# Two transformer layers with differential and stick-breaking attention over prompt and cache

A Trainium2 kernel in raw Bass, and a series of changes to it. Each change is traced through the code, then its result is given.

Each layer runs as a series of phases, and each phase has its own buffers, semaphores and a block with one instruction stream for each engine it uses. `phase_samples` handles `DEC_BATCH` = 8 samples with two attention kinds each, `a` = 0 and `a` = 1, so item `b * 2 + a` counts 16 items. SP loads keys and values and stores results, TensorE transposes and multiplies, ScalarE evaluates exponentials and sigmoids, and VectorE does maxima, scans, scaling and the last copy into `o_st`. Item 0 and the start of the second item are unrolled, a `Fori` loop on each of these four engines covers samples 1 to 7, and the end of the last item follows the loop. Absolute semaphore counts, computed from the item number, order the engines and the transfers.

## The inputs

The reference program's inputs, by name, type and shape:

~~~text
x_prompt: float32 [1, 1024, 1024]
x_sample: float32 [8, 16, 1024]
cache_da_k: float32 [2, 8, 2048, 4, 128]
cache_da_v: float32 [2, 8, 2048, 4, 128]
cache_sb_k: float32 [2, 8, 2048, 8, 64]
cache_sb_v: float32 [2, 8, 2048, 8, 64]
norm_w: float32 [2, 1024]
w_in: float32 [2, 1024, 6144]
lambda_qk: float32 [2, 4, 64]
subln_w: float32 [2, 128]
w_proj_da: float32 [2, 512, 1024]
w_proj_sb: float32 [2, 512, 1024]
w_out: float32 [2, 1024, 1024]
final_norm_w: float32 [1024]
~~~

## The kernel

This version passes the check below. Parts that the changes do not touch are left out, as marked.

~~~python
import math
from contextlib import ExitStack
import numpy as np
import concourse.bass as bass
from concourse import mybir
F32 = mybir.dt.float32
F32R = mybir.dt.float32r
ACT = mybir.ActivationFunctionType
ALU = mybir.AluOpType
AX = mybir.AxisListType
P = 128
DEPTH, D_MODEL = 2, 1024
SEQ, DEC_BATCH, DEC_SEQ, PAST_LEN = 1024, 8, 16, 2048
CHUNK, HEAD_DIM, WIDTH = 64, 64, 512
EPS = 1e-6
SCALE = HEAD_DIM ** -0.5
NEG = -1e30
NT = (SEQ + DEC_BATCH * DEC_SEQ) // P
NP_T = SEQ // P
KC = D_MODEL // P
NC = WIDTH // P
BLK = 512
NBLK = 12
PAIRS = NBLK // 2
GROUPS = 2 * NT
RING = 6
KT = PAST_LEN // P
KEYS = PAST_LEN + DEC_SEQ
PIECE = 4
NPIECE = KT // PIECE
ORDER = ["q_da", "k_da", "v_da", "v_sb", "q_sb", "k_sb", "g_da", "g_sb", "ga0", "ga1", "gb0", "gb1"]
COLS = {"q_da": 0, "k_da": 1, "v_da": 2, "g_da": 3, "q_sb": 4, "k_sb": 5, "v_sb": 6, "g_sb": 7,
        "ga0": 8, "ga1": 9, "gb0": 10, "gb1": 11}
def open_scope(nc):
    scope = ExitStack()
    sbuf = lambda name, shape, dt=F32: scope.enter_context(nc.sbuf_tensor(name, shape, dt))
    psum = lambda name, shape: scope.enter_context(nc.psum_tensor(name, shape, F32))
    return scope, sbuf, psum
# ... lines 39 to 43 left out
def start_phase(nc, round0):
    for sem, value in round0:
        nc.gpsimd.sem_inc(sem, value)
    nc.all_engine_barrier()
class Steps:
    def __init__(self, eng, sem, base=0):
        self.eng, self.sem, self.base, self.n = eng, sem, base, 0
    def __call__(self, ins):
        self.n += 1
        ins.then_inc(self.sem, 1)
        self.eng.wait_ge(self.sem, self.base + self.n)
def phase_project(nc, l, dram, const):
    scope, sbuf, psum = open_scope(nc)
    with scope:
# ... lines 58 to 61 left out
        S = {n: scope.enter_context(nc.semaphore("A_" + n)) for n in names}
# ... lines 63 to 83 left out
        HALF = KC // 2
        with nc.Block() as block:
            @block.sync
            def _(sp):
                def load_w(blk, first):
                    for half in range(2):
                        if not first:
                            sp.wait_ge(S["w_lo_done"], 2 * blk + half - 1)
                        sp.dma_start(w_raw[:, half, :], dram["w_in"][l, blk, half]).then_inc(w_sems[half], 16)
                def store(pair, i):
                    sp.wait_ge(S["psum_free"], pair * GROUPS + i + 1)
# ... lines 95 to 126 left out
            def _(pe):
# ... lines 128 to 136 left out
                def product(base, i, t, b, first_pair):
                    if not (first_pair and i < RING):
                        pe.wait_ge(S["psum_free"], base + i - RING + 1)
                    n = 0
# ... lines 141 to 162 left out
            def _(act):
# ... lines 164 to 176 left out
                def split_hi(blk, uses):
                    if uses is not None:
                        act.wait_ge(S["mm_done"], uses)
                    for half in range(2):
# ... lines 181 to 184 left out
                def blk_buf(blk):
                    return buf[0]
# ... lines 187 to 228 left out
            def _(dve):
# ... lines 230 to 276 left out
                LAG = RING - 1
# ... lines 278 to 317 left out
def phase_prompt(nc, l, dram, const):
    scope, sbuf, psum = open_scope(nc)
    with scope:
        kinds = ["q_da", "k_da", "v_da", "q_sb", "k_sb", "v_sb"]
        names = ["in_" + k for k in kinds] + [
            "tr_done", "tr_free", "qk_done", "neg_max", "probs_ready", "s_free",
            "pv_done", "o_ready", "dve_step", "ost0", "ost1"]
        S = {n: scope.enter_context(nc.semaphore("B_" + n)) for n in names}
        nat = {k: sbuf("B_" + k, [P, NP_T, P]) for k in kinds}
# ... lines 327 to 338 left out
        HD = HEAD_DIM
        LOADS = 8
# ... lines 341 to 343 left out
        R_ALL = LOADS + sum(da_rounds) + sum(sb_rounds)
        assert R_ALL % 2 == 0
        ITEMS = 2 * NP_T
        NSTEPS = 5 * NP_T + 3 * NP_T
        start_phase(nc, [(S["in_" + k], 16) for k in kinds] + [(S[k], R_ALL) for k in ("tr_done", "tr_free")]
                    + [(S[k], ITEMS) for k in ("qk_done", "neg_max", "probs_ready", "s_free", "pv_done", "o_ready")]
                    + [(S["ost0"], 16 * NP_T), (S["ost1"], 16 * NP_T), (S["dve_step"], NSTEPS)])
        with nc.Block() as block:
            @block.sync
            def _(sp):
                with sp.Fori(1, NC + 1) as h:
                    for k in kinds:
                        sp.wait_ge(S["pv_done"], h * ITEMS)
                        src = dram[k][l] if k[0] in "kv" else dram[k]
                        sp.dma_start(nat[k][:, :, :], src[0:SEQ, bass.ts(h - 1, P)].rearrange("(t p) c -> p t c", p=P))\
                            .then_inc(S["in_" + k], 16)
                    for n in range(ITEMS):
                        sp.wait_ge(S["o_ready"], h * ITEMS + n + 1)
                        dst = dram["o_da"] if n < NP_T else dram["o_sb"]
                        qb = n % NP_T
                        sp.dma_start(dst[qb * P:(qb + 1) * P, bass.ts(h - 1, P)], o_st[:, n % 2, :]).then_inc(S[f"ost{n % 2}"], 16)
                for s in range(2):
                    sp.wait_ge(S[f"ost{s}"], 16 * (NC + 1) * NP_T)
            @block.tensor
            def _(pe):
                with pe.Fori(1, NC + 1) as h:
                    rnd = [0]
                    def round_begin():
                        pe.wait_ge(S["tr_free"], h * R_ALL + max(rnd[0] - 1, 0))
# ... lines 373 to 416 left out
            def _(act):
                with act.Fori(1, NC + 1) as h:
                    rnd = [0]
                    def take(dst, n):
                        for r in range((n + 3) // 4):
                            w = (min(n, 4 * r + 4) - 4 * r) * P
                            act.wait_ge(S["tr_done"], h * R_ALL + rnd[0] + 1)
                            nc.scalar.activation(dst[:, 4 * r * P:4 * r * P + w], tr[:, rnd[0] % 2, 0:w], ACT.Copy)\
                                .then_inc(S["tr_free"], 1)
                            rnd[0] += 1
                    act.wait_ge(S["qk_done"], h * ITEMS)
                    for dst in (qt[0], kt[0], qt[1], kt[1]):
                        take(dst, NP_T)
                    for n in range(ITEMS):
                        a, qb = n // NP_T, n % NP_T
                        keys = (qb + 1) * P
                        act.wait_ge(S["neg_max"], h * ITEMS + n + 1)
                        if a == 0:
                            if n:
                                act.wait_ge(S["tr_done"], h * R_ALL + rnd[0])
                            for m in range(2):
                                ins = nc.scalar.activation(fun[:, m, 0:keys], sc[:, m, 0:keys], ACT.Exp, scale=SCALE,
                                                           bias=stats[:, 2 + m:3 + m], accum_out=stats[:, 4 + m:5 + m])
                            ins.then_inc(S["s_free"], 1)
                        else:
                            if qb:
                                act.wait_ge(S["probs_ready"], h * ITEMS + n)
                            for u in range(2):
                                nc.scalar.activation(fun[:, u, 0:keys], sc[:, u, 0:keys], ACT.Sigmoid, scale=-SCALE)
                                ins = nc.scalar.activation(sig[:, u, 0:keys], sc[:, u, 0:keys], ACT.Sigmoid, scale=SCALE)
                            ins.then_inc(S["s_free"], 1)
                        act.wait_ge(S["pv_done"], h * ITEMS + n)
                        for u in range(1 if a == 0 else 2):
                            take(wt[:, u, :], qb + 1)
            @block.vector
            def _(dve):
                with dve.Fori(1, NC + 1) as h:
                    nsteps = NSTEPS
                    step = Steps(dve, S["dve_step"], h * nsteps)
                    def mask(n):
                        a, qb = n // NP_T, n % NP_T
                        keys = (qb + 1) * P
                        dve.wait_ge(S["qk_done"], h * ITEMS + n + 1)
                        diag = sc[:, :, qb * P:keys]
                        ins = nc.vector.tensor_tensor(diag, diag, (mask_da if a == 0 else mask_sb)[:, None, :].to_broadcast([P, 2, P]),
                                                      ALU.add)
                        if a == 0:
                            step(ins)
                            if n:
                                dve.wait_ge(S["probs_ready"], h * ITEMS + n)
                            step(nc.vector.tensor_reduce(out=stats[:, 0:2], in_=sc[:, :, 0:keys], axis=AX.X, op=ALU.max))
                            nc.vector.tensor_scalar(stats[:, 2:4], stats[:, 0:2], -SCALE, None, ALU.mult).then_inc(S["neg_max"], 1)
                        else:
                            ins.then_inc(S["neg_max"], 1)
                    def weights(n):
                        a, qb = n // NP_T, n % NP_T
                        keys = (qb + 1) * P
                        dve.wait_ge(S["s_free"], h * ITEMS + n + 1)
                        if a == 0:
                            step(nc.vector.reciprocal(stats[:, 6:8], stats[:, 4:6]))
                            step(nc.vector.tensor_tensor(stats[:, 8:9], stats[:, 7:8], nlam[:, :], ALU.mult))
                            step(nc.vector.tensor_scalar(fun[:, 1, 0:keys], fun[:, 1, 0:keys], stats[:, 8:9], None, ALU.mult))
                            nc.vector.scalar_tensor_tensor(out=fun[:, 0, 0:keys], in0=fun[:, 0, 0:keys], scalar=stats[:, 6:7],
                                                           in1=fun[:, 1, 0:keys], op0=ALU.mult, op1=ALU.add)\
                                .then_inc(S["probs_ready"], 1)
                        else:
                            step(nc.vector.memset(surv[:, :, keys - 1:keys], 1.0))
                            for u in range(2):
                                step(nc.vector.tensor_tensor_scan(surv[:, u, keys - 2::-1], fun[:, u, keys - 1:0:-1],
                                                                  fun[:, u, keys - 1:0:-1], 1.0, ALU.mult, ALU.bypass))
                            nc.vector.tensor_tensor(surv[:, :, 0:keys], surv[:, :, 0:keys], sig[:, :, 0:keys], ALU.mult)\
                                .then_inc(S["probs_ready"], 1)
                    def out(n):
                        dve.wait_ge(S["pv_done"], h * ITEMS + n + 1)
                        dve.wait_ge(S[f"ost{n % 2}"], h * (16 * NP_T) + 16 * (n // 2))
                        nc.vector.tensor_copy(o_st[:, n % 2, :], ov[:, n % 2, 0:P]).then_inc(S["o_ready"], 1)
                    for n in range(ITEMS):
                        mask(n)
                        if n >= 1:
                            out(n - 1)
                        weights(n)
                    out(ITEMS - 1)
                    assert step.n == nsteps
        end_phase(nc, S.values())
def phase_samples(nc, l, dram, const):
    scope, sbuf, psum = open_scope(nc)
    B = DEC_BATCH
    with scope:
        names = ["q_in", "kn_in", "vn_in", "q_tr", "qz_ready", "zero_set",
                 "ktr_a", "ktr_v", "ktf_a", "ktf_v", "ptr_a", "ptr_v", "ptf_a", "ptf_v", "qzc_ready", "qk_done",
                 "neg_max", "s_free", "probs_ready", "pv_done", "osc_ready", "sel_done", "o_ready", "dve_step", "v_used",
                 "k0", "k1", "k2", "k3", "v0", "v1", "v2", "v3", "ost0", "ost1"]
        S = {n: scope.enter_context(nc.semaphore("C_" + n)) for n in names}
        k_in = [sbuf(f"C_k{s}", [P, PIECE, BLK]) for s in range(4)]
        v_in = [sbuf(f"C_v{s}", [P, PIECE, BLK]) for s in range(4)]
        kt = [sbuf(f"C_kt{a}", [P, NC, KEYS]) for a in range(2)]
        k_new = [sbuf(f"C_kn{a}", [DEC_SEQ, BLK]) for a in range(2)]
        v_new = [sbuf(f"C_vn{a}", [DEC_SEQ, BLK]) for a in range(2)]
        q_nat = [sbuf(f"C_q{a}", [P, BLK]) for a in range(2)]
        qz = [sbuf(f"C_qz{a}", [P, B, NC, 2 * DEC_SEQ]) for a in range(2)]
        qzc = [sbuf(f"C_qzc{a}", [P, NC, 2 * DEC_SEQ]) for a in range(2)]
        fun = sbuf("C_fun", [P, KEYS])
        sig = sbuf("C_sig", [P, KEYS])
        surv = sbuf("C_surv", [P, KEYS])
        pt = sbuf("C_pt", [P, KT + 1, P])
        stats = sbuf("C_stats", [P, 8])
        osc = sbuf("C_osc", [P, P])
        o_st = sbuf("C_o_st", [HEAD_DIM, 2, P])
        sc = psum("C_sc", [P, 4 * BLK + BLK])
        tr = psum("C_tr", [P, 2, BLK])
        ov = psum("C_ov", [P, BLK])
        ident, nlam = const["ident"], const["nlam"]
        mask_new, own, pair_sum, lam_row = const["mask_new"], const["own"], const["pair_sum"], const["lam_row"]
        k_sems, v_sems = [S[f"k{s}"] for s in range(4)], [S[f"v{s}"] for s in range(4)]
        KA, KV, PA, PV = 9, 8, 3, 2
        DSTEPS = 4
        with nc.Block() as block:
            @block.sync
            def _(sp):
                for a in range(2):
                    src = dram["q_da" if a == 0 else "q_sb"]
                    sp.dma_start(q_nat[a][:, :], src[SEQ:SEQ + P, :]).then_inc(S["q_in"], 16)
                def load_k(b, a, first):
                    for s in range(NPIECE):
                        if not first:
                            sp.wait_ge(S["ktr_v"], b * (2 * KV) + (a - 1) * KV + 2 * (s + 1))
                        src = dram["cache_da_k" if a == 0 else "cache_sb_k"]
                        sp.dma_start(k_in[s][:, :, :], src[l, b, s]).then_inc(k_sems[s], 16)
                    if not (type(b) is int and b == 0):
                        sp.wait_ge(S["ktr_a"], b * (2 * KA) + (a - 1) * KA)
                    sp.dma_start(k_new[a][:, :], dram["k_da" if a == 0 else "k_sb"][l, bass.ds(b * DEC_SEQ + SEQ, DEC_SEQ), :])\
                        .then_inc(S["kn_in"], 16)
                def load_v(b, a, first):
                    for s in range(NPIECE):
                        if not first:
                            sp.wait_ge(S["v_used"], b * (2 * NPIECE) + (a - 1) * NPIECE + s + 1)
                        src = dram["cache_da_v" if a == 0 else "cache_sb_v"]
                        sp.dma_start(v_in[s][:, :, :], src[l, b, s]).then_inc(v_sems[s], 16)
                    if not (type(b) is int and b == 0):
                        sp.wait_ge(S["pv_done"], b * 2 + a - 1)
                    sp.dma_start(v_new[a][:, :], dram["v_da" if a == 0 else "v_sb"][l, bass.ds(b * DEC_SEQ + SEQ, DEC_SEQ), :])\
                        .then_inc(S["vn_in"], 16)
                def store(b, a):
                    row = b * DEC_SEQ + SEQ if type(b) is int else sp.snap(b * DEC_SEQ + SEQ)
                    sp.wait_ge(S["o_ready"], b * 2 + a + 1)
                    for c in (1, 2, 3, 0):
                        sp.dma_start(dram["o_da" if a == 0 else "o_sb"][bass.ds(row, DEC_SEQ), c * P:(c + 1) * P],
                                     o_st[c * DEC_SEQ:(c + 1) * DEC_SEQ, a, :]).then_inc(S[f"ost{a}"], 16)
                load_k(0, 0, True)
                load_v(0, 0, True)
                load_k(0, 1, False)
                load_v(0, 1, False)
                store(0, 0)
                with sp.Fori(1, B) as b:
                    load_k(b, 0, False)
                    store(b - 1, 1)
                    load_v(b, 0, False)
                    load_k(b, 1, False)
                    load_v(b, 1, False)
                    store(b, 0)
                store(B - 1, 1)
                for a in range(2):
                    sp.wait_ge(S[f"ost{a}"], 16 * NC * B)
            @block.tensor
            def _(pe):
                for a in range(2):
                    pe.wait_ge(S["q_in"], 32)
                    for c in range(NC):
                        last = nc.tensor.transpose(tr[:, a, c * P:(c + 1) * P], q_nat[a][:, c * P:(c + 1) * P], ident[:, :])
                    last.then_inc(S["q_tr"], 1)
                pe.wait_ge(S["qz_ready"], 2)
                def keys_transposed(b, a):
                    for r in range(NPIECE * NC + 1):
                        s, c = r // NC, r % NC
                        bank, n = r % 2, r // 2
                        if n >= 1 and r < NPIECE * NC:
                            pe.wait_ge(S["ktf_a" if bank == 0 else "ktf_v"], (b * 2 + a) * (KA, KV)[bank] + n)
                        if r == NPIECE * NC - 1:
                            pe.wait_ge(S["ktf_a"], (b * 2 + a) * KA + n + 1)
                            pe.wait_ge(S["kn_in"], (b * 2 + a + 1) * 16)
                        if r < NPIECE * NC:
                            if c == 0:
                                pe.wait_ge(k_sems[s], (b * 2 + a + 1) * 16)
                            for j in range(PIECE):
                                last = nc.tensor.transpose(tr[:, bank, j * P:(j + 1) * P], k_in[s][:, j, c * P:(c + 1) * P], ident[:, :])
                        else:
                            for j in range(NC):
                                last = nc.tensor.transpose(tr[:, bank, j * DEC_SEQ:(j + 1) * DEC_SEQ], k_new[a][:, j * P:(j + 1) * P],
                                                           ident[0:DEC_SEQ, 0:DEC_SEQ])
                        last.then_inc(S["ktr_a" if bank == 0 else "ktr_v"], 1)
                def scores(b, a):
                    pe.wait_ge(S["qzc_ready"], b * 2 + a + 1)
                    pe.wait_ge(S["ktf_a"], (b * 2 + a + 1) * KA)
                    pe.wait_ge(S["ktf_v"], (b * 2 + a + 1) * KV)
                    if not (type(b) is int and b == 0 and a == 0):
                        pe.wait_ge(S["s_free"], b * 2 + a)
                    for o in range(0, KEYS, BLK):
                        w = min(BLK, KEYS - o)
                        for c in range(NC):
                            last = nc.tensor.matmul(sc[32 * c:32 * c + 32, o:o + w], qzc[a][:, c, :], kt[a][:, c, o:o + w],
                                                    start=True, stop=True)
                    last.then_inc(S["qk_done"], 1)
                def values(b, a, keys_items=2):
                    item = b * 2 + a
                    pe.wait_ge(S["probs_ready"], item + 1)
                    src = fun if a == 0 else surv
                    for r in range(KT // 4 + 1):
                        bank, n = r % 2, r // 2
                        if n >= 1:
                            pe.wait_ge(S["ptf_a" if bank == 0 else "ptf_v"], item * (PA, PV)[bank] + n)
                        else:
                            pe.wait_ge(S["ktf_a" if bank == 0 else "ktf_v"], (item + keys_items) * (KA, KV)[bank])
                        if r < KT // 4:
                            for j in range(4):
                                last = nc.tensor.transpose(tr[:, bank, j * P:(j + 1) * P], src[:, (4 * r + j) * P:(4 * r + j + 1) * P], ident[:, :])
                        else:
                            last = nc.tensor.transpose(tr[0:DEC_SEQ, bank, 0:P], src[:, PAST_LEN:KEYS], ident[:, :])
                        last.then_inc(S["ptr_a" if bank == 0 else "ptr_v"], 1)
                    pe.wait_ge(S["ptf_a"], (item + 1) * PA)
                    pe.wait_ge(S["ptf_v"], (item + 1) * PV)
                    pe.wait_ge(S["vn_in"], (item + 1) * 16)
                    if not (type(b) is int and item == 0):
                        pe.wait_ge(S["o_ready"], item)
                    for j in range(KT):
                        if j % PIECE == 0:
                            pe.wait_ge(v_sems[j // PIECE], (item + 1) * 16)
                        for c in range(NC):
                            last = nc.tensor.matmul(ov[32 * c:32 * c + 32, 0:P], pt[:, j, 32 * c:32 * c + 32],
                                                    v_in[j // PIECE][:, j % PIECE, c * P:(c + 1) * P],
                                                    start=(j == 0), stop=False)
                        if j % PIECE == PIECE - 1:
                            last.then_inc(S["v_used"], 1)
                    for c in range(NC):
                        last = nc.tensor.matmul(ov[32 * c:32 * c + 32, 0:P], pt[0:DEC_SEQ, KT, 32 * c:32 * c + 32],
                                                v_new[a][:, c * P:(c + 1) * P], start=False, stop=True)
                    last.then_inc(S["pv_done"], 1)
                    pe.wait_ge(S["osc_ready"], item + 1)
                    nc.tensor.matmul(ov[0:HEAD_DIM, P:2 * P], pair_sum[:, :], osc[:, :], start=True, stop=True).then_inc(S["sel_done"], 1)
                keys_transposed(0, 0)
                scores(0, 0)
                keys_transposed(0, 1)
                values(0, 0)
                scores(0, 1)
                with pe.Fori(1, B) as b:
                    keys_transposed(b, 0)
# ... lines 662 to 668 left out
            def _(act):
                def take_keys(b, a):
                    if not (type(b) is int and b == 0):
                        act.wait_ge(S["qk_done"], b * 2 + a - 1)
                    for n in range(KA):
# ... lines 674 to 681 left out
                def take_probs(b, a):
                    item = b * 2 + a
                    if not (type(b) is int and item == 0):
                        act.wait_ge(S["pv_done"], item)
                    for n in range(PA):
# ... lines 687 to 700 left out
                        nc.scalar.activation(fun[:, :], sc[:, 0:KEYS], ACT.Sigmoid, scale=-SCALE)
                        nc.scalar.activation(sig[:, :], sc[:, 0:KEYS], ACT.Sigmoid, scale=SCALE).then_inc(S["s_free"], 1)
                def body(b):
                    functions(b, 0)
                    take_keys(b, 1)
                    take_probs(b, 0)
                    functions(b, 1)
                take_keys(0, 0)
                body(0)
                with act.Fori(1, B) as b:
                    take_keys(b, 0)
                    take_probs(b - 1, 1)
                    body(b)
                take_probs(B - 1, 1)
            @block.vector
            def _(dve):
                prologue = Steps(dve, S["dve_step"])
                for a in range(2):
                    prologue(nc.vector.memset(qz[a][:, :, :, :], 0.0))
                for a in range(2):
                    dve.wait_ge(S["q_tr"], a + 1)
                    t4 = tr[:, a, :].rearrange("p (c b t) -> p b c t", c=NC, b=B)
                    for u in range(2):
                        rows = slice(u * HEAD_DIM, (u + 1) * HEAD_DIM)
                        ins = nc.vector.tensor_copy(qz[a][rows, :, :, u * DEC_SEQ:(u + 1) * DEC_SEQ], t4[rows])
                        if u == 0:
                            prologue(ins)
                        else:
                            ins.then_inc(S["qz_ready"], 1)
                dve.wait_ge(S["qz_ready"], 2)
                NPRO = prologue.n
                steps = {"n": 0}
                def step(b, ins):
                    steps["n"] += 1
                    ins.then_inc(S["dve_step"], 1)
                    dve.wait_ge(S["dve_step"], b * DSTEPS + NPRO + steps["n"])
                def queries(b, a):
                    if not (type(b) is int and b == 0):
                        dve.wait_ge(S["qk_done"], b * 2 + a - 1)
                    src = qz[a][:, b, :, :] if type(b) is int else qz[a][:, bass.ds(b, 1), :, :].rearrange("p a c t -> p (a c) t")
                    nc.vector.tensor_copy(qzc[a][:, :, :], src).then_inc(S["qzc_ready"], 1)
                def take_keys(b, a):
                    for n in range(KV):
                        r = 2 * n + 1
                        s, c = r // NC, r % NC
                        dve.wait_ge(S["ktr_v"], (b * 2 + a) * KV + n + 1)
                        nc.vector.tensor_copy(kt[a][:, c, s * BLK:(s + 1) * BLK], tr[:, 1, :]).then_inc(S["ktf_v"], 1)
                def take_probs(b, a):
                    item = b * 2 + a
                    if not (type(b) is int and item == 0):
                        dve.wait_ge(S["pv_done"], item)
                    for n in range(PV):
                        r = 2 * n + 1
                        dve.wait_ge(S["ptr_v"], item * PV + n + 1)
                        nc.vector.tensor_copy(pt[:, 4 * r:4 * r + 4, :], tr[:, 1, :].rearrange("p (j c) -> p j c", j=4)).then_inc(S["ptf_v"], 1)
                def before(b, a):
                    dve.wait_ge(S["qk_done"], b * 2 + a + 1)
                    if a == 0:
                        step(b, nc.vector.tensor_reduce(out=stats[:, 0:1], in_=sc[:, 0:KEYS], axis=AX.X, op=ALU.max))
                        nc.vector.tensor_scalar(stats[:, 1:2], stats[:, 0:1], -SCALE, None, ALU.mult).then_inc(S["neg_max"], 1)
                    else:
                        new = sc[:, PAST_LEN:KEYS]
                        nc.vector.tensor_tensor(new, new, mask_new[:, :], ALU.add).then_inc(S["neg_max"], 1)
                def after(b, a):
                    dve.wait_ge(S["s_free"], b * 2 + a + 1)
                    if a == 0:
                        step(b, nc.vector.reciprocal(stats[:, 3:4], stats[:, 2:3]))
                        nc.vector.tensor_tensor(stats[:, 4:5], stats[:, 3:4], lam_row[:, :], ALU.mult).then_inc(S["probs_ready"], 1)
                        dve.wait_ge(S["probs_ready"], b * 2 + a + 1)
                    else:
                        step(b, nc.vector.memset(surv[:, KEYS - 1:KEYS], 1.0))
                        step(b, nc.vector.tensor_tensor_scan(surv[:, KEYS - 2::-1], fun[:, KEYS - 1:0:-1], fun[:, KEYS - 1:0:-1],
                                                             1.0, ALU.mult, ALU.bypass))
                        nc.vector.tensor_tensor(surv[:, :], surv[:, :], sig[:, :], ALU.mult).then_inc(S["probs_ready"], 1)
                def out(b, a):
                    item = b * 2 + a
                    dve.wait_ge(S["pv_done"], item + 1)
                    if a == 0:
                        nc.vector.tensor_scalar(osc[:, :], ov[:, 0:P], stats[:, 4:5], None, ALU.mult).then_inc(S["osc_ready"], 1)
                    else:
                        nc.vector.tensor_tensor(osc[:, :], ov[:, 0:P], own[:, :], ALU.mult).then_inc(S["osc_ready"], 1)
                    dve.wait_ge(S["sel_done"], item + 1)
                    if not (type(b) is int and b == 0):
                        dve.wait_ge(S[f"ost{a}"], b * (16 * NC))
                    nc.vector.tensor_copy(o_st[:, a, :], ov[0:HEAD_DIM, P:2 * P]).then_inc(S["o_ready"], 1)
                def body(b):
                    before(b, 0)
                    after(b, 0)
                    queries(b, 1)
                    take_keys(b, 1)
                    take_probs(b, 0)
                    out(b, 0)
                    before(b, 1)
                    after(b, 1)
                queries(0, 0)
                take_keys(0, 0)
                body(0)
                per = steps["n"]
                assert per == DSTEPS, per
                with dve.Fori(1, B) as b:
                    steps["n"] = 0
                    queries(b, 0)
                    take_keys(b, 0)
                    take_probs(b - 1, 1)
                    out(b - 1, 1)
                    body(b)
                take_probs(B - 1, 1)
                out(B - 1, 1)
        end_phase(nc, S.values())
def phase_merge(nc, l, dram, const):
    scope, sbuf, psum = open_scope(nc)
    D = D_MODEL
    with scope:
        names = ["w_raw0", "w_raw1", "w_hi_done", "w_lo_done", "sub_in", "in_o", "in_g", "in1", "sq_done", "var_ready", "sd_ready",
                 "y_ready", "y_tr", "y_hi", "y_lo", "proj_done", "m_ready", "m_tr", "m_hi", "m_lo", "out_done",
                 "x_ready", "dve_step", "x_stored"]
        S = {n: scope.enter_context(nc.semaphore("D_" + n)) for n in names}
        w_raw = sbuf("D_w_raw", [P, 2, D])
        NW = 2 * NC + KC
        w_hi = sbuf("D_w_hi", [P, NW, D], F32R)
        w_lo = sbuf("D_w_lo", [P, NW, D], F32R)
        o_in = sbuf("D_o_in", [P, 2, BLK])
        g_in = sbuf("D_g_in", [P, 6, BLK])
        x_in = sbuf("D_x_in", [P, D])
        x_out = sbuf("D_x_out", [P, D])
        y_hi = sbuf("D_y_hi", [P, KC, P], F32R)
        y_lo = sbuf("D_y_lo", [P, KC, P], F32R)
        m = sbuf("D_m", [P, D])
        m2 = sbuf("D_m2", [P, D])
        m_hi = sbuf("D_m_hi", [P, KC, P], F32R)
        m_lo = sbuf("D_m_lo", [P, KC, P], F32R)
        subw = sbuf("D_subw", [P, P])
        stats = sbuf("D_stats", [P, 16])
        tr = psum("D_tr", [P, 2, BLK])
        ab = psum("D_ab", [P, 2, D])
        ov = psum("D_ov", [P, D])
        ident, lam_c = const["ident"], const["lam_c"]
        w_sems = [S["w_raw0"], S["w_raw1"]]
        H2 = KC // 2
        NSTEPS = 10
        start_phase(nc, [(S["in_o"], 16 * 4), (S["in_g"], 16 * 4), (S["in1"], 16)]
                    + [(S[k], 1) for k in ("sq_done", "var_ready", "sd_ready", "y_ready", "proj_done", "m_ready", "out_done", "x_ready")]
                    + [(S[k], 2) for k in ("y_tr", "y_hi", "y_lo", "m_tr", "m_hi", "m_lo")]
                    + [(S["x_stored"], 16), (S["dve_step"], NSTEPS)])
        with nc.Block() as block:
            @block.sync
            def _(sp):
                sp.dma_start(subw[:, :], dram["subln_w"][l]).then_inc(S["sub_in"], 16)
                for r in range(NW):
                    if r >= 2:
                        sp.wait_ge(S["w_lo_done"], r - 1)
                    sp.dma_start(w_raw[:, r % 2, :], dram["w_merge"][l, r]).then_inc(w_sems[r % 2], 16)
                with sp.Fori(1, NT + 1) as i:
                    rows = bass.ts(i - 1, P)
                    sp.wait_ge(S["y_tr"], i * 2)
                    for a, o in enumerate(("o_da", "o_sb")):
                        sp.dma_start(o_in[:, a, :], dram[o][rows, :]).then_inc(S["in_o"], 16)
                    for a, g in enumerate(("g_da", "g_sb")):
                        sp.dma_start(g_in[:, a, :], dram[g][rows, :]).then_inc(S["in_o"], 16)
                    sp.wait_ge(S["m_ready"], i)
                    for a in range(4):
                        sp.dma_start(g_in[:, 2 + a, :], dram["gates"][a, rows, :]).then_inc(S["in_g"], 16)
                    sp.wait_ge(S["x_ready"], i)
                    sp.dma_start(x_in[:, :], dram["x"][i - 1]).then_inc(S["in1"], 16)
                    sp.wait_ge(S["x_ready"], i + 1)
                    sp.dma_start(dram["x"][i - 1], x_out[:, :]).then_inc(S["x_stored"], 16)
                sp.wait_ge(S["x_stored"], 16 * (NT + 1))
            @block.tensor
            def _(pe):
                def product(out, lhs_hi, lhs_lo, k0, r0, n_k):
                    n = 0
                    for k in range(n_k):
                        for a, w in ((lhs_hi, w_hi), (lhs_hi, w_lo), (lhs_lo, w_hi)):
                            for half in range(2):
                                last = nc.tensor.matmul(out[:, half * BLK:(half + 1) * BLK], a[:, k0 + k, :],
                                                        w[:, r0 + k, half * BLK:(half + 1) * BLK],
                                                        start=(n == 0), stop=(n == 3 * n_k - 1))
                            n += 1
                    return last
                def transposes(src, sem):
                    for half in range(2):
                        for k in range(H2):
                            c = half * H2 + k
                            last = nc.tensor.transpose(tr[:, half, k * P:(k + 1) * P], src(c), ident[:, :])
                        last.then_inc(sem, 1)
                pe.wait_ge(S["w_lo_done"], NW)
                with pe.Fori(1, NT + 1) as i:
                    pe.wait_ge(S["y_ready"], i + 1)
                    pe.wait_ge(S["m_lo"], i * 2)
                    transposes(lambda c: o_in[:, c // NC, (c % NC) * P:(c % NC + 1) * P], S["y_tr"])
                    pe.wait_ge(S["y_lo"], i * 2 + 2)
                    product(ab[:, 0, :], y_hi, y_lo, 0, 0, NC)
                    product(ab[:, 1, :], y_hi, y_lo, NC, NC, NC).then_inc(S["proj_done"], 1)
                    pe.wait_ge(S["m_ready"], i + 1)
                    transposes(lambda c: m[:, c * P:(c + 1) * P], S["m_tr"])
                    pe.wait_ge(S["m_lo"], i * 2 + 2)
                    pe.wait_ge(S["x_ready"], i)
                    product(ov, m_hi, m_lo, 0, 2 * NC, KC).then_inc(S["out_done"], 1)
            @block.scalar
            def _(act):
                for r in range(NW):
                    act.wait_ge(w_sems[r % 2], 16 * (r // 2 + 1))
                    nc.scalar.activation(w_hi[:, r, :], w_raw[:, r % 2, :], ACT.Copy).then_inc(S["w_hi_done"], 1)
                with act.Fori(1, NT + 1) as i:
                    act.wait_ge(S["var_ready"], i + 1)
                    nc.scalar.activation(stats[:, 4:8], stats[:, 0:4], ACT.Sqrt).then_inc(S["sd_ready"], 1)
                    for src, hi, tr_sem, hi_sem, used in ((tr, y_hi, "y_tr", "y_hi", "proj_done"), (tr, m_hi, "m_tr", "m_hi", "out_done")):
                        act.wait_ge(S[used], i)
                        for half in range(2):
                            act.wait_ge(S[tr_sem], i * 2 + half + 1)
                            nc.scalar.activation(hi[:, half * H2:(half + 1) * H2, :],
                                                 tr[:, half, :].rearrange("p (k c) -> p k c", k=H2), ACT.Copy).then_inc(S[hi_sem], 1)
# ... lines 913 to 933 left out
                    def take_lo(hi, lo, hi_sem, lo_sem, half):
                        dve.wait_ge(S[hi_sem], i * 2 + half + 1)
                        nc.vector.tensor_tensor(lo[:, half * H2:(half + 1) * H2, :], tr[:, half, :].rearrange("p (k c) -> p k c", k=H2),
                                                hi[:, half * H2:(half + 1) * H2, :].bitcast(F32), ALU.subtract).then_inc(S[lo_sem], 1)
# ... lines 938 to 956 left out
def phase_final(nc, dram, const):
    scope, sbuf, psum = open_scope(nc)
    with scope:
        names = ["x_in0", "x_in1", "x_in2", "w_in", "sq_done", "var_ready", "sd_ready", "y_ready", "dve_step", "st0", "st1", "st2"]
        S = {n: scope.enter_context(nc.semaphore("E_" + n)) for n in names}
# ... lines 962 to 967 left out
            def _(sp):
                sp.dma_start(w[:, :], dram["final_norm_w"]).then_inc(S["w_in"], 16)
                for t in range(NT + 2):
                    if t < NT:
                        if t >= 3:
                            sp.wait_ge(S[f"st{t % 3}"], 16 * (t // 3))
                        sp.dma_start(x[:, t % 3, :], dram["x"][t]).then_inc(S[f"x_in{t % 3}"], 16)
                    if t >= 2:
                        sp.wait_ge(S["y_ready"], t - 1)
                        sp.dma_start(dram["y"][t - 2], x[:, (t - 2) % 3, :]).then_inc(S[f"st{(t - 2) % 3}"], 16)
                for s in range(3):
                    sp.wait_ge(S[f"st{s}"], 16 * (NT // 3))
            @block.scalar
            def _(act):
                for t in range(NT):
                    act.wait_ge(S[f"x_in{t % 3}"], 16 * (t // 3 + 1))
                    if t:
                        act.wait_ge(S["sq_done"], t)
                    nc.scalar.activation(sq[:, :], x[:, t % 3, :], ACT.Square, accum_out=stats[:, 0:1]).then_inc(S["sq_done"], 1)
                    act.wait_ge(S["var_ready"], t + 1)
                    nc.scalar.activation(stats[:, 2:3], stats[:, 1:2], ACT.Sqrt).then_inc(S["sd_ready"], 1)
            @block.vector
            def _(dve):
                step = Steps(dve, S["dve_step"])
                dve.wait_ge(S["w_in"], 16)
                for t in range(NT):
                    dve.wait_ge(S["sq_done"], t + 1)
                    nc.vector.tensor_scalar(stats[:, 1:2], stats[:, 0:1], 1.0 / D_MODEL, EPS, ALU.mult, ALU.add).then_inc(S["var_ready"], 1)
                    dve.wait_ge(S["sd_ready"], t + 1)
                    if t:
                        dve.wait_ge(S["y_ready"], t)
                    step(nc.vector.reciprocal(stats[:, 3:4], stats[:, 2:3]))
                    nc.vector.scalar_tensor_tensor(out=x[:, t % 3, :], in0=x[:, t % 3, :], scalar=stats[:, 3:4], in1=w[:, :],
                                                   op0=ALU.mult, op1=ALU.mult).then_inc(S["y_ready"], 1)
def build(nc, dram):
    with ExitStack() as scope:
        sbuf = lambda name, shape: scope.enter_context(nc.sbuf_tensor(name, shape, F32))
# ... lines 1005 to 1011 left out
        const["loaded"] = scope.enter_context(nc.semaphore("const_loaded"))
# ... lines 1013 to 1015 left out
            def _(sp):
                sp.dma_start(dram["x"].rearrange("t p c -> (t p) c"), dram["x_all"].rearrange("t p c -> (t p) c")).then_inc(const["loaded"], 16)
                for name in loads:
                    sp.dma_start(const[name][:, :], dram["c_" + name]).then_inc(const["loaded"], 16)
                sp.wait_ge(const["loaded"], 16 * const["n_loads"])
# ... lines 1021 to 1026 left out
def shape_constants():
    half = HEAD_DIM // 2
    pos = np.concatenate([np.arange(SEQ), np.tile(PAST_LEN + np.arange(DEC_SEQ), DEC_BATCH)]).astype(np.float32)
# ... lines 1030 to 1049 left out
def kernel(x_prompt, x_sample, cache_da_k, cache_da_v, cache_sb_k, cache_sb_v,
# ... lines 1051 to 1069 left out
    dram = {k: nc.dram_tensor("in_" + k, v.shape, F32, kind="ExternalInput").ap() for k, v in arrays.items()}
    for k in ("cache_da_k", "cache_da_v", "cache_sb_k", "cache_sb_v"):
        dram[k] = dram[k].rearrange("l b (s j p) c -> l b s p j c", p=P, j=PIECE)
    ALL = NT * P
    outs = {"y": (NT, P, D_MODEL), **{k: (DEPTH, ALL, WIDTH) for k in ("k_da", "v_da", "k_sb", "v_sb")}}
    for k, shape in outs.items():
        dram[k] = nc.dram_tensor("out_" + k, shape, F32, kind="ExternalOutput").ap()
    scratch = {"x": (NT, P, D_MODEL), "gates": (4, ALL, WIDTH),
               **{k: (ALL, WIDTH) for k in ("q_da", "q_sb", "g_da", "g_sb", "o_da", "o_sb")}}
    for k, shape in scratch.items():
        dram[k] = nc.dram_tensor("tmp_" + k, shape, F32, kind="Internal").ap()
# ... lines 1081 to 1090 left out
~~~

## The check

Each version is built for the chip and then run in the instruction-level simulator with its race detector on. The run must end, and the outputs must be finite and agree with the reference within bounds. A version can fail by a data race (a PSUM bank conflict among them), a semaphore race, a deadlock, NaN or inf, wrong values, a read of memory that it has not written, or a refusal by the build. The simulator fills memory that was never written with NaN and refuses most reads of bytes that still belong to an earlier tile.

## Change 1, to the kernel above

~~~diff
--- before.py
+++ after.py
@@ -530,6 +530,7 @@
         k_sems, v_sems = [S[f"k{s}"] for s in range(4)], [S[f"v{s}"] for s in range(4)]
         KA, KV, PA, PV = 9, 8, 3, 2
         DSTEPS = 4
+        start_phase(nc, [(S["ost0"], 16 * NC), (S["ost1"], 16 * NC)])
         with nc.Block() as block:
             @block.sync
             def _(sp):
@@ -576,7 +577,7 @@
                     store(b, 0)
                 store(B - 1, 1)
                 for a in range(2):
-                    sp.wait_ge(S[f"ost{a}"], 16 * NC * B)
+                    sp.wait_ge(S[f"ost{a}"], 16 * NC * (B + 1))
             @block.tensor
             def _(pe):
                 for a in range(2):
@@ -780,8 +781,7 @@
                     else:
                         nc.vector.tensor_tensor(osc[:, :], ov[:, 0:P], own[:, :], ALU.mult).then_inc(S["osc_ready"], 1)
                     dve.wait_ge(S["sel_done"], item + 1)
-                    if not (type(b) is int and b == 0):
-                        dve.wait_ge(S[f"ost{a}"], b * (16 * NC))
+                    dve.wait_ge(S[f"ost{a}"], b * (16 * NC) + 16 * NC)
                     nc.vector.tensor_copy(o_st[:, a, :], ov[0:HEAD_DIM, P:2 * P]).then_inc(S["o_ready"], 1)
                 def body(b):
                     before(b, 0)
~~~

The change adds a `start_phase` call to `phase_samples` that credits `ost0` and `ost1` with `16 * NC` each, raises the closing waits by that amount, and makes the `ost{a}` wait in `out` unconditional and higher by it. Two things are to be checked: whether `out` overwrites `o_st[:, a, :]` only after the previous stores from it have landed, and whether the credit is ordered before every other use of `ost0` and `ost1`.

`store(b, a)` issues `NC` = 4 transfers from `o_st`, each adding 16 to `ost{a}`, so 64 per call. The store for `b` stands behind `sp.wait_ge(S["o_ready"], b * 2 + a + 1)`, and that count is raised by the very copy that follows the wait in `out(b, a)`. While `out` waits, only `b` stores of that `a` can have been issued, so `ost{a}` can hold no more than 64 + 64 * `b`.

The wait asks for `b * (16 * NC) + 16 * NC`, the same number. It passes only with the full count of all earlier transfers, and no later transfer can fill a gap. At `b` = 0 the credit alone meets it.

`start_phase` runs `nc.gpsimd.sem_inc(sem, value)` for both semaphores and then `nc.all_engine_barrier()`. The `nc.Block()` holding every store and every wait comes after that barrier, so the credit precedes them all. The closing waits ask for 16 * 4 * 9 = 576, which is the credit of 64 plus eight stores of 64.

Verdict: it passes the check.

Result: the version passed the check.

## Change 2, on top of change 1

~~~diff
--- before.py
+++ after.py
@@ -530,7 +530,6 @@
         k_sems, v_sems = [S[f"k{s}"] for s in range(4)], [S[f"v{s}"] for s in range(4)]
         KA, KV, PA, PV = 9, 8, 3, 2
         DSTEPS = 4
-        start_phase(nc, [(S["ost0"], 16 * NC), (S["ost1"], 16 * NC)])
         with nc.Block() as block:
             @block.sync
             def _(sp):
~~~

The change removes the `start_phase` call from `phase_samples`, so `ost0` and `ost1` get no credit before the block, and leaves the waits on them as they were. Two things are to be checked: whether the increments made to `ost0` before the copy in `out(0, 0)` can reach the value awaited there, and whether all stores together bring each `ost{a}` to `16 * NC * (B + 1)`.

Only the transfers in `store(b, 0)` increment `ost0` now, four times 16 per call. The first call, `store(0, 0)`, begins with `sp.wait_ge(S["o_ready"], b * 2 + a + 1)`, that is `o_ready` at 1. The first increment of `o_ready` belongs to the `tensor_copy` into `o_st` at the end of `out(0, 0)`. In front of that copy stands `dve.wait_ge(S[f"ost{a}"], b * (16 * NC) + 16 * NC)`, which at `b` = 0 asks for 64 while `ost0` holds 0.

So VectorE waits for 64 from `ost0`, SP would supply it only after `o_ready` reaches 1, and VectorE would raise `o_ready` only after its wait. TensorE runs on into `keys_transposed(1, 0)` and stops at `k_sems[0]`, since `load_k(1, 0)` comes after `store(0, 0)` on SP. Nothing can move: a deadlock.

The closing waits hold a second fault: eight stores give 512 against `16 * NC * (B + 1)` = 576. SP never gets that far, because it is parked in `store(0, 0)`.

Verdict: it deadlocks.

Result: the version deadlocked.

~~~text
DeadlockException: Deadlock detected!
simulate(): machine quiescent with 26 timeline(s) still parked — deadlock:
  core 0 I-4007: parked on SemWait { wait: SyncWait { sync_type: semaphore, id: 169, ant_name: Some("C_o_ready"), wait_mode: sem_ge_imm, wait_value: Some(1), wait_reg: None }, receive_overhead_ns: 0 }
  core 0 I-4531: parked on DeviceAcquire { device: Engine { engine: PE, component: WAIT_STAGE }, role: OTHER, parts: DeviceParts { mask: 65535, mode: 0 } }
  core 0 I-4531: parked on SemWait { wait: SyncWait { sync_type: semaphore, id: 172, ant_name: Some("C_k0"), wait_mode: sem_ge_reg, wait_value: None, wait_reg: Some("PE_tmp_4528") }, receive_overhead_ns: 29 }
  core 0 I-4532: parked on DeviceAcquire { device: Engine { engine: PE, component: WAIT_STAGE }, role: OTHER, parts: DeviceParts { mask: 65535, mode: 0 } }
[cut]
~~~

## Change 3, on top of change 1

~~~diff
--- before.py
+++ after.py
@@ -781,7 +781,8 @@
                     else:
                         nc.vector.tensor_tensor(osc[:, :], ov[:, 0:P], own[:, :], ALU.mult).then_inc(S["osc_ready"], 1)
                     dve.wait_ge(S["sel_done"], item + 1)
-                    dve.wait_ge(S[f"ost{a}"], b * (16 * NC) + 16 * NC)
+                    if not (type(b) is int and b == 0):
+                        dve.wait_ge(S[f"ost{a}"], b * (16 * NC))
                     nc.vector.tensor_copy(o_st[:, a, :], ov[0:HEAD_DIM, P:2 * P]).then_inc(S["o_ready"], 1)
                 def body(b):
                     before(b, 0)
~~~

The change makes the `ost{a}` wait in `out` of `phase_samples` conditional again with the value `b * (16 * NC)`, keeping the `start_phase` credit and the closing waits. Two things are to be checked: whether the closing waits for `16 * NC * (B + 1)` are met exactly when all stores have landed, and whether the wait in `out` keeps `o_st[:, a, :]` intact until its previous stores have landed.

Each `store` adds 4 * 16 = 64 to `ost{a}`, and eight stores per `a` add 512. The credit adds 64 before the block, ahead of the barrier in `start_phase`. The closing waits ask for `16 * NC * (B + 1)` = 576 = 64 + 512, so they pass only when the last transfer has landed.

The wait in `out` asks for `b * 64`, which credit and `b` - 1 stores meet, so it does not cover store `b` - 1. Another path does. `out(b, a)` first waits for `pv_done` at `item + 1`, raised in `values` after all four `v_sems` waits at `(item + 1) * 16`. SP issues `load_v(b, a)` after `store(b - 1, a)` for both values of `a`.

The stores have 16 rows and those loads 128, so each uses all 16 engines of SP's queue. The Trainium skill's DMA page states that once a later descriptor of an engine's queue completes, an earlier one has finished reading. Full load counts therefore mean that `o_st[:, a, :]` has been read before the copy rewrites it.

Verdict: it passes the check.

Result: the version passed the check.
